# Buffer-reuse waits in the scan output stage's carried-state scaling on the Scalar and Vector engines

A Trainium2 kernel in raw Bass, reviewed for correctness before it was run.

## The reference

~~~python
import jax, jax.numpy as jnp
from jax import lax
import numpy as np
D_MODEL = 1024
BATCH = 1
SEQ = 1024
DEPTH = 1
GRID_W = 64
CTX_LEN = 256
LN_EPS = 1e-5
DEEPNORM_ALPHA = (2.0 * DEPTH) ** 0.25
DEEPNORM_BETA = (8.0 * DEPTH) ** -0.25
SSD_EXPAND = 2
D_INNER = SSD_EXPAND * D_MODEL
SSD_HEAD_DIM = 64
SSD_HEADS = D_INNER // SSD_HEAD_DIM
SSD_GROUPS = 4
SSD_STATE = 128
SSD_CHUNK = 128
CONV_W = 5
CONV_CH = D_INNER + 2 * SSD_GROUPS * SSD_STATE
ATTN_HEAD_DIM = 64
ATTN_Q_HEADS = 16
ATTN_KV_HEADS = 4
GQA_GROUP = ATTN_Q_HEADS // ATTN_KV_HEADS
ATTN_WIDTH = ATTN_Q_HEADS * ATTN_HEAD_DIM
KV_WIDTH = ATTN_KV_HEADS * ATTN_HEAD_DIM
WINDOW = 128
ATTN_BLOCK = 128
ATTN_SCALE = ATTN_HEAD_DIM ** -0.5
ROPE_BASE = 10000.0
ROPE_AXIS_DIM = ATTN_HEAD_DIM // 2
N_IN = D_INNER + CONV_CH + 2 * SSD_HEADS + ATTN_WIDTH + 2 * KV_WIDTH + 2 * D_MODEL
N_EXPERTS = 16
EXPERT_FF = 1024
CAPACITY_FACTOR = 2
kernel_name = "hybrid_ssd_swa_ecmoe_dit_block"
def layer_norm(x):
    xf = x.astype(jnp.float32)
    mu = jnp.mean(xf, -1, keepdims=True)
    var = jnp.mean(jnp.square(xf - mu), -1, keepdims=True)
    return ((xf - mu) * lax.rsqrt(var + LN_EPS)).astype(x.dtype)
def layer_norm_affine(x, g, b):
    xf = x.astype(jnp.float32)
    mu = jnp.mean(xf, -1, keepdims=True)
    var = jnp.mean(jnp.square(xf - mu), -1, keepdims=True)
    y = (xf - mu) * lax.rsqrt(var + LN_EPS) * g.astype(jnp.float32) + b.astype(jnp.float32)
    return y.astype(x.dtype)
def rms_norm(xf, g):
    return xf * lax.rsqrt(jnp.mean(jnp.square(xf), -1, keepdims=True) + LN_EPS) * g.astype(jnp.float32)
def modulate(h, shift, scale):
    return h * (1.0 + scale) + shift
def axial_rope(rows, dtype):
    row = jnp.repeat(jnp.arange(rows, dtype=jnp.float32), GRID_W)
    col = jnp.tile(jnp.arange(GRID_W, dtype=jnp.float32), rows)
    inv_freq = ROPE_BASE ** (-jnp.arange(0, ROPE_AXIS_DIM, 2, dtype=jnp.float32) / ROPE_AXIS_DIM)
    ang_r = row[:, None] * inv_freq[None, :]
    ang_c = col[:, None] * inv_freq[None, :]
    ang = jnp.concatenate([ang_r, ang_r, ang_c, ang_c], -1)
    return (jnp.cos(ang).astype(dtype)[None, :, None, :],
            jnp.sin(ang).astype(dtype)[None, :, None, :])
def apply_rope(x, cos, sin):
    x1, x2, x3, x4 = jnp.split(x, 4, axis=-1)
    rot = jnp.concatenate([-x2, x1, -x4, x3], -1)
    return x * cos + rot * sin
def split_projection(p):
    sizes = (D_INNER, CONV_CH, 2 * SSD_HEADS, ATTN_WIDTH, KV_WIDTH, KV_WIDTH, 2 * D_MODEL)
    points = []
    acc = 0
    for s in sizes[:-1]:
        acc += s
        points.append(acc)
    return jnp.split(p, points, axis=-1)
def depthwise_conv_centred(x, w, b):
    y = lax.conv_general_dilated(
        x, w[:, None, :], window_strides=(1,),
        padding=[(CONV_W // 2, CONV_W // 2)],
        dimension_numbers=("NWC", "WIO", "NWC"),
        feature_group_count=x.shape[-1])
    return y + b
def ssd_chunked(xdt, da, bm, cm, init_state):
    b, L, H, P = xdt.shape
    G, N = bm.shape[2], bm.shape[3]
    R = H // G
    Q = SSD_CHUNK
    nc = L // Q
    xdt = xdt.astype(jnp.float32).reshape(b, nc, Q, G, R, P)
    da = da.astype(jnp.float32).reshape(b, nc, Q, G, R)
    bm = bm.astype(jnp.float32).reshape(b, nc, Q, G, N)
    cm = cm.astype(jnp.float32).reshape(b, nc, Q, G, N)
    a_cum = jnp.cumsum(da, axis=2)
    seg = a_cum[:, :, :, None] - a_cum[:, :, None, :]
    lower = jnp.tril(jnp.ones((Q, Q), dtype=bool))[:, :, None, None]
    decay = jnp.exp(jnp.where(lower, seg, -jnp.inf))
    lmat = jnp.einsum("bcign,bcjgn->bcijg", cm, bm)[..., None] * decay
    y_diag = jnp.einsum("bcijgr,bcjgrp->bcigrp", lmat, xdt)
    decay_end = jnp.exp(a_cum[:, :, -1:] - a_cum)
    chunk_states = jnp.einsum("bcjgn,bcjgr,bcjgrp->bcgrpn", bm, decay_end, xdt)
    chunk_decay = jnp.exp(a_cum[:, :, -1])
    def step(s, inp):
        dec, st = inp
        return s * dec[..., None, None] + st, s
    init = init_state.astype(jnp.float32).reshape(b, G, R, P, N)
    final, s_prev = lax.scan(step, init, (jnp.moveaxis(chunk_decay, 1, 0),
                                          jnp.moveaxis(chunk_states, 1, 0)))
    s_prev = jnp.moveaxis(s_prev, 0, 1)
    y_off = jnp.einsum("bcign,bcigr,bcgrpn->bcigrp", cm, jnp.exp(a_cum), s_prev)
    y = (y_diag + y_off).reshape(b, L, H, P)
    return y, final.reshape(b, H, P, N)
def ssd_core(xbc, dt_raw, a_log, dt_bias, state_f, state_b):
    b, L, _ = xbc.shape
    xs, bm, cm = jnp.split(xbc, [D_INNER, D_INNER + SSD_GROUPS * SSD_STATE], axis=-1)
    xs = xs.reshape(b, L, SSD_HEADS, SSD_HEAD_DIM)
    bm = bm.reshape(b, L, SSD_GROUPS, SSD_STATE)
    cm = cm.reshape(b, L, SSD_GROUPS, SSD_STATE)
    dt = jax.nn.softplus(dt_raw.reshape(b, L, 2, SSD_HEADS).astype(jnp.float32)
                         + dt_bias.astype(jnp.float32))
    da = dt * (-jnp.exp(a_log.astype(jnp.float32)))
    xdt = xs.astype(jnp.float32)[:, :, None] * dt[..., None]
    y_f, fin_f = ssd_chunked(xdt[:, :, 0], da[:, :, 0], bm, cm, state_f)
    y_b, fin_b = ssd_chunked(jnp.flip(xdt[:, :, 1], 1), jnp.flip(da[:, :, 1], 1),
                             jnp.flip(bm, 1), jnp.flip(cm, 1), state_b)
    return y_f + jnp.flip(y_b, 1), xs, fin_f, fin_b
def ssd_output(y, xs, z, d_skip, norm_w):
    b, L = z.shape[:2]
    y = y + d_skip.astype(jnp.float32)[:, None] * xs.astype(jnp.float32)
    y = y.reshape(b, L, D_INNER) * jax.nn.silu(z.astype(jnp.float32))
    return rms_norm(y, norm_w).astype(z.dtype)
def windowed_attention(q, k, v, k_ctx, v_ctx, sink):
    b, L = q.shape[:2]
    nblk = L // ATTN_BLOCK
    span = ATTN_BLOCK + 2 * WINDOW
    kp = jnp.pad(k, ((0, 0), (WINDOW, WINDOW), (0, 0), (0, 0)))
    vp = jnp.pad(v, ((0, 0), (WINDOW, WINDOW), (0, 0), (0, 0)))
    qg = q.reshape(b, L, ATTN_KV_HEADS, GQA_GROUP, ATTN_HEAD_DIM) * ATTN_SCALE
    q_off = jnp.arange(ATTN_BLOCK)
    k_off = jnp.arange(span)
    rel = (k_off[None, :] - WINDOW) - q_off[:, None]
    s_sink = jnp.broadcast_to(
        sink.astype(jnp.float32).reshape(ATTN_KV_HEADS, GQA_GROUP, 1, 1),
        (b, ATTN_KV_HEADS, GQA_GROUP, ATTN_BLOCK, 1))
    def block(i):
        start = i * ATTN_BLOCK
        qb = lax.dynamic_slice_in_dim(qg, start, ATTN_BLOCK, axis=1)
        kb = lax.dynamic_slice_in_dim(kp, start, span, axis=1)
        vb = lax.dynamic_slice_in_dim(vp, start, span, axis=1)
        key_pos = start - WINDOW + k_off
        valid = (jnp.abs(rel) <= WINDOW) & ((key_pos >= 0) & (key_pos < L))[None, :]
        s_loc = jnp.einsum("bqkrd,bskd->bkrqs", qb, kb).astype(jnp.float32)
        s_loc = jnp.where(valid, s_loc, -jnp.inf)
        s_ctx = jnp.einsum("bqkrd,bskd->bkrqs", qb, k_ctx).astype(jnp.float32)
        p = jax.nn.softmax(jnp.concatenate([s_loc, s_ctx, s_sink], -1), axis=-1).astype(v.dtype)
        o = (jnp.einsum("bkrqs,bskd->bqkrd", p[..., :span], vb)
             + jnp.einsum("bkrqs,bskd->bqkrd", p[..., span:-1], v_ctx))
        return o.reshape(b, ATTN_BLOCK, ATTN_WIDTH)
    out = lax.map(block, jnp.arange(nblk))
    return jnp.moveaxis(out, 0, 1).reshape(b, L, ATTN_WIDTH)
def context_attention(q, k, v, sink):
    b, S = q.shape[:2]
    qg = q.reshape(b, S, ATTN_KV_HEADS, GQA_GROUP, ATTN_HEAD_DIM) * ATTN_SCALE
    s = jnp.einsum("bqkrd,bskd->bkrqs", qg, k).astype(jnp.float32)
    s_sink = jnp.broadcast_to(
        sink.astype(jnp.float32).reshape(ATTN_KV_HEADS, GQA_GROUP, 1, 1),
        (b, ATTN_KV_HEADS, GQA_GROUP, S, 1))
    p = jax.nn.softmax(jnp.concatenate([s, s_sink], -1), axis=-1)[..., :-1].astype(v.dtype)
    o = jnp.einsum("bkrqs,bskd->bqkrd", p, v)
    return o.reshape(b, S, ATTN_WIDTH)
def merge_branches(y_ssd, y_attn, gates, w_ssd_br, w_attn_br, w_o, b_o):
    g_ssd, g_attn = jnp.split(jax.nn.sigmoid(gates), 2, axis=-1)
    m = g_ssd * (y_ssd @ w_ssd_br) + g_attn * (y_attn @ w_attn_br)
    return m @ w_o + b_o
def token_mixer(h, hc, cos, sin, w_in, conv_w, conv_b, a_log, dt_bias, d_skip, ssd_norm_w,
                attn_sink, w_ssd_br, w_attn_br, w_o, b_o, with_ctx_out):
    b, L, _ = h.shape
    S = hc.shape[1]
    zc, xbcc, dtc, qc, kc, vc, gc = split_projection(hc @ w_in)
    xbcc = jax.nn.silu(depthwise_conv_centred(xbcc, conv_w, conv_b))
    zero = jnp.zeros((b, SSD_HEADS, SSD_HEAD_DIM, SSD_STATE), jnp.float32)
    yc_core, xsc, fin_f, fin_b = ssd_core(xbcc, dtc, a_log, dt_bias, zero, zero)
    kc = kc.reshape(b, S, ATTN_KV_HEADS, ATTN_HEAD_DIM)
    vc = vc.reshape(b, S, ATTN_KV_HEADS, ATTN_HEAD_DIM)
    z, xbc, dtr, q, k, v, g = split_projection(h @ w_in)
    xbc = jax.nn.silu(depthwise_conv_centred(xbc, conv_w, conv_b))
    y_core, xs, _, _ = ssd_core(xbc, dtr, a_log, dt_bias, fin_f, fin_b)
    y_ssd = ssd_output(y_core, xs, z, d_skip, ssd_norm_w)
    q = apply_rope(q.reshape(b, L, ATTN_Q_HEADS, ATTN_HEAD_DIM), cos, sin)
    k = apply_rope(k.reshape(b, L, ATTN_KV_HEADS, ATTN_HEAD_DIM), cos, sin)
    v = v.reshape(b, L, ATTN_KV_HEADS, ATTN_HEAD_DIM)
    y_attn = windowed_attention(q, k, v, kc, vc, attn_sink)
    y = merge_branches(y_ssd, y_attn, g, w_ssd_br, w_attn_br, w_o, b_o)
    yc = None
    if with_ctx_out:
        yc_ssd = ssd_output(yc_core, xsc, zc, d_skip, ssd_norm_w)
        yc_attn = context_attention(qc.reshape(b, S, ATTN_Q_HEADS, ATTN_HEAD_DIM), kc, vc, attn_sink)
        yc = merge_branches(yc_ssd, yc_attn, gc, w_ssd_br, w_attn_br, w_o, b_o)
    return y, yc
def expert_choice_ffn(h, w_router, w_gate_up, w_down):
    b, L, D = h.shape
    cap = CAPACITY_FACTOR * L // N_EXPERTS
    aff = jax.nn.softmax((h @ w_router).astype(jnp.float32), axis=-1)
    gate_vals, idx = lax.top_k(jnp.swapaxes(aff, 1, 2), cap)
    xs = jax.vmap(lambda hb, ib: hb[ib])(h, idx)
    gu = jnp.einsum("becd,edf->becf", xs, w_gate_up)
    g, u = jnp.split(gu, 2, axis=-1)
    ye = jnp.einsum("becf,efd->becd", jax.nn.silu(g) * u, w_down)
    ye = ye * gate_vals[..., None].astype(h.dtype)
    return jax.vmap(lambda ib, yb: jnp.zeros((L, D), h.dtype).at[ib.reshape(-1)].add(yb.reshape(-1, D)))(idx, ye)
def setup_inputs(seed: int = 0) -> dict:
    key = jax.random.key(seed)
    ks = jax.random.split(key, 26)
    f32 = jnp.float32
    def nrm(k, shape, scale):
        return jax.random.normal(k, shape, f32) * scale
    dt0 = jnp.exp(jax.random.uniform(ks[9], (DEPTH, 2, SSD_HEADS), f32,
                                     minval=np.log(1e-3), maxval=np.log(1e-1)))
    return {
        "x": nrm(ks[0], (BATCH, SEQ, D_MODEL), 1.0),
        "c": nrm(ks[1], (BATCH, D_MODEL), 1.0),
        "ctx": nrm(ks[2], (BATCH, CTX_LEN, D_MODEL), 1.0),
        "c_ctx": nrm(ks[3], (D_MODEL,), 1.0),
        "w_ada": nrm(ks[4], (DEPTH, D_MODEL, 6 * D_MODEL), 0.5 * D_MODEL ** -0.5),
        "b_ada": nrm(ks[5], (DEPTH, 6 * D_MODEL), 0.02),
        "w_in": nrm(ks[6], (DEPTH, D_MODEL, N_IN), D_MODEL ** -0.5),
        "conv_w": nrm(ks[7], (DEPTH, CONV_W, CONV_CH), CONV_W ** -0.5),
        "conv_b": nrm(ks[8], (DEPTH, CONV_CH), 0.02),
        "a_log": jnp.log(jax.random.uniform(ks[10], (DEPTH, 2, SSD_HEADS), f32, minval=1.0, maxval=16.0)),
        "dt_bias": dt0 + jnp.log(-jnp.expm1(-dt0)),
        "d_skip": 1.0 + nrm(ks[11], (DEPTH, SSD_HEADS), 0.1),
        "ssd_norm_w": 1.0 + nrm(ks[12], (DEPTH, D_INNER), 0.02),
        "attn_sink": nrm(ks[13], (DEPTH, ATTN_Q_HEADS), 0.5),
        "w_ssd_br": nrm(ks[14], (DEPTH, D_INNER, D_MODEL), DEEPNORM_BETA * D_INNER ** -0.5),
        "w_attn_br": nrm(ks[15], (DEPTH, ATTN_WIDTH, D_MODEL), DEEPNORM_BETA * ATTN_WIDTH ** -0.5),
        "w_o": nrm(ks[16], (DEPTH, D_MODEL, D_MODEL), DEEPNORM_BETA * D_MODEL ** -0.5),
        "b_o": nrm(ks[17], (DEPTH, D_MODEL), 0.02),
        "ln1_g": 1.0 + nrm(ks[18], (DEPTH, D_MODEL), 0.02),
        "ln1_b": nrm(ks[19], (DEPTH, D_MODEL), 0.02),
        "w_router": nrm(ks[20], (DEPTH, D_MODEL, N_EXPERTS), D_MODEL ** -0.5),
        "w_gate_up": nrm(ks[21], (DEPTH, N_EXPERTS, D_MODEL, 2 * EXPERT_FF), D_MODEL ** -0.5),
        "w_down": nrm(ks[22], (DEPTH, N_EXPERTS, EXPERT_FF, D_MODEL), DEEPNORM_BETA * EXPERT_FF ** -0.5),
        "ln2_g": 1.0 + nrm(ks[23], (DEPTH, D_MODEL), 0.02),
        "ln2_b": nrm(ks[24], (DEPTH, D_MODEL), 0.02),
    }
def reference(x, c, ctx, c_ctx, w_ada, b_ada, w_in, conv_w, conv_b, a_log, dt_bias, d_skip,
              ssd_norm_w, attn_sink, w_ssd_br, w_attn_br, w_o, b_o, ln1_g, ln1_b,
              w_router, w_gate_up, w_down, ln2_g, ln2_b):
    L = x.shape[1]
    rows = L // GRID_W
    cos, sin = axial_rope(rows, x.dtype)
    xc = ctx
    for l in range(DEPTH):
        last = l == DEPTH - 1
        mod = jax.nn.silu(c) @ w_ada[l] + b_ada[l]
        mod_c = jax.nn.silu(c_ctx) @ w_ada[l] + b_ada[l]
        sh1, sc1, g1, sh2, sc2, g2 = [m[:, None, :] for m in jnp.split(mod, 6, axis=-1)]
        csh1, csc1, cg1, csh2, csc2, cg2 = [m[None, None, :] for m in jnp.split(mod_c, 6, axis=-1)]
        h = modulate(layer_norm(x), sh1, sc1)
        hc = modulate(layer_norm(xc), csh1, csc1)
        y, yc = token_mixer(h, hc, cos, sin, w_in[l], conv_w[l], conv_b[l], a_log[l], dt_bias[l],
                            d_skip[l], ssd_norm_w[l], attn_sink[l], w_ssd_br[l], w_attn_br[l],
                            w_o[l], b_o[l], not last)
        x = layer_norm_affine(DEEPNORM_ALPHA * x + g1 * y, ln1_g[l], ln1_b[l])
        h = modulate(layer_norm(x), sh2, sc2)
        x = layer_norm_affine(DEEPNORM_ALPHA * x + g2 * expert_choice_ffn(h, w_router[l], w_gate_up[l], w_down[l]),
                              ln2_g[l], ln2_b[l])
        if not last:
            xc = layer_norm_affine(DEEPNORM_ALPHA * xc + cg1 * yc, ln1_g[l], ln1_b[l])
            hc = modulate(layer_norm(xc), csh2, csc2)
            xc = layer_norm_affine(DEEPNORM_ALPHA * xc + cg2 * expert_choice_ffn(hc, w_router[l], w_gate_up[l], w_down[l]),
                                   ln2_g[l], ln2_b[l])
    return x
_drawn_inputs = setup_inputs
def setup_inputs(seed=0):
    import zlib
    import numpy as np
    out = dict(_drawn_inputs(seed))
    spreads = {}
    factors = {'ctx': 8.0,
     'c_ctx': 7.171,
     'b_ada': 8.0,
     'conv_b': 8.0,
     'a_log': 2.875,
     'dt_bias': 3.77,
     'd_skip': 8.0,
     'ssd_norm_w': 64.0,
     'attn_sink': 28.624,
     'w_attn_br': 4.516,
     'b_o': 8.0,
     'ln1_g': 8.37,
     'ln1_b': 8.164,
     'ln2_g': 8.357,
     'ln2_b': 8.274,
     'w_router': 4.088,
     'w_gate_up': 3.796,
     'w_down': 3.792}
    for name, (base, spread) in spreads.items():
        noise = np.random.default_rng([zlib.crc32(name.encode()), seed]).standard_normal(out[name].shape)
        drawn = base * np.exp(spread * noise) if base else spread * noise
        out[name] = __import__('jax').numpy.asarray(drawn.astype(out[name].dtype))
    for name, factor in factors.items():
        out[name] = (out[name] * factor).astype(out[name].dtype)
    return out
~~~

## The kernel before

This version failed with a data race:

~~~text
RaceCondition: Single-core race (core 0)
WRITE(y_part) without proper synchronization with prior op READ(y_part) which is Pool instruction #189, but this WRITE is only synchronized with Pool instructions through #188.
Prior Instruction I-6051 :  PL TensorTensor wait:S[y_sum_step]>=1 out=[dt.float32@y_total_set:[[512, 128], [1, 512]]] in=[dt.float32@y_part_set:[[2048, 128], [1, 512]], dt.float32@y_pre_set:[[1024, 128], [1, 512]]] op=AluOpType.add  update:S[y_sum_step]++1
Current Instruction I-5557 : DVE TensorTensor wait:S[y_sum_step]>=1 out=[dt.float32@y_part_set:[[2048, 128], [1, 512]]] in=[dt.float32@y_off_ps_set:[[1024, 128], [1, 512]], dt.float32@y_tab_set+80:[[960, 128], [1, 8], [0, 64]]] op=AluOpType.mult  update:S[y_front_read]++1
~~~

Parts that the change does not touch are left out, as marked.

~~~python
from contextlib import ExitStack
import numpy as np
import concourse.bass as bass
from concourse import mybir
ALU = mybir.AluOpType
ACT = mybir.ActivationFunctionType
AX_X = mybir.AxisListType.X
F32 = mybir.dt.float32
F32R = mybir.dt.float32r
U32 = mybir.dt.uint32
ds = bass.ds
P = 128
D = 1024
KT = D // P
SEQ = 1024
CTX = 256
TOK = CTX + SEQ
NCHUNK = TOK // P
CCHUNK = CTX // P
LCHUNK = SEQ // P
D_INNER = 2048
GROUPS = 4
STATE = 128
CONV_W = 5
CONV_CH = D_INNER + 2 * GROUPS * STATE
HEADS = 32
HPG = HEADS // GROUPS
PDIM = 64
QH = 16
KVH = 4
HD = 64
GRID_W = 64
WINDOW = 128
FF = 1024
EXPERTS = 16
CAP = 2 * SEQ // EXPERTS
EPS = 1e-5
ALPHA = 2.0 ** 0.25
SCALE = HD ** -0.5
NEG = -1e30
# ... lines 41 to 47 left out
BLANK = WINDOW
KV_LAT0 = CTX + BLANK
KV_TOK = KV_LAT0 + SEQ + BLANK
def shape_constants():
# ... lines 52 to 70 left out
    return {
        "lanes": np.ascontiguousarray(np.tile(np.concatenate([-np.eye(4), -np.eye(4), np.eye(4), np.eye(4)]).astype(np.float32)[:, :, None],
# ... lines 73 to 80 left out
class Stage:
# ... lines 82 to 85 left out
    def sem(self, name):
        self.sems.append(self.nc.alloc_semaphore(name=name))
# ... lines 88 to 97 left out
    def scratch(self, name, shape):
        return self.nc.dram_tensor(name, shape, F32).ap()
def own(stack, nc, name, shape, dtype=F32):
    return stack.enter_context(nc.sbuf_tensor(name, shape, dtype))
def bank(stack, nc, name, shape, dtype=F32):
    return stack.enter_context(nc.psum_tensor(name, shape, dtype))
def adaln_stage(s, mod):
    nc = s.nc
    NB = 2 * D // 512
# ... lines 107 to 159 left out
def norm_stage(s, mod, hi, lo):
    nc = s.nc
    DONE = 2 * D
# ... lines 163 to 320 left out
def project_f_stage(s, hi, lo, xbcF, xbcT, qkH, qkL, gF):
    nc = s.nc
    NX, NQK, NG = CONV_CH // P, (QH + KVH) * HD // P, 2 * D // P
    NQ = QH * HD // P
    PAD = 2 + CTX + 4 + SEQ + 2
    W_OUT = PAD - 4
    with ExitStack() as st:
# ... lines 328 to 357 left out
        CS = CONV_W + 1
        wv = s.x["w_in"][0].rearrange("(k p) n -> p k n", p=P)
        NF = NX + NQK + NG
# ... lines 361 to 593 left out
def project_t_stage(s, hi, lo, zT, vT, dtT):
    nc = s.nc
    NZ, VW, DW = D_INNER // 512, KVH * HD, 2 * HEADS
    STAGED = 4
# ... lines 598 to 699 left out
def decay_stage(s, dtT, tabs, cumrow, logrow):
    nc = s.nc
    W = 2 * HEADS
    CUM, ECUM, DT, WX, DEC = range(5)
    FLOOR = 2.0 ** -26
    SERIES = [1.0 / (2 * n + 1) for n in range(8, 0, -1)]
    with ExitStack() as st:
# ... lines 707 to 725 left out
        with nc.Block() as block:
# ... lines 727 to 742 left out
            def _(dve):
# ... lines 744 to 749 left out
                V = nc.vector
# ... lines 751 to 822 left out
def states_stage(s, xbcT, tabs, before):
    nc = s.nc
    WX, DEC = range(2)
    XB = D_INNER + GROUPS * STATE
    PAIRS = [(n, CCHUNK - 1 - n if n < CCHUNK else NCHUNK + CCHUNK - 1 - n) for n in range(NCHUNK)]
# ... lines 828 to 857 left out
            @block.tensor
            def _(pe):
                for n, chunks in enumerate(PAIRS):
                    for d, c in enumerate(chunks):
                        pe.wait_ge(loaded[c], 32)
                        pe.wait_ge(xw_made, 2 * n + d + 1)
                        if n >= 1:
                            pe.wait_ge(made, 2 * n + d + 1)
                        for g in range(GROUPS):
                            mm = nc.tensor.matmul(add[:, d, 512 * g:512 * g + 512], xb[:, c, D_INNER + STATE * g:D_INNER + STATE * g + STATE],
                                                  xw[:, d, n % 2, 512 * g:512 * g + 512], start=True, stop=True)
                        mm.then_inc(added, 1)
            @block.vector
            def _(dve):
                dve.memset(state[:, :, 0, :], 0.0).then_inc(made, 2)
                for n, chunks in enumerate(PAIRS):
                    b = n % 2
                    for d, c in enumerate(chunks):
                        dve.wait_ge(made, 2 * n + d + 1)
                        dve.wait_ge(loaded[c], 32)
                        if n > CCHUNK:
                            dve.wait_ge(kept[d][1 - b], 16 * ((n - 1) // 2))
                        nc.vector.tensor_tensor(heads(state[:, d, 1 - b]), heads(state[:, d, b]), column(c, DEC, d), ALU.mult).then_inc(decayed, 1)
                        dve.wait_ge(decayed, 2 * n + d + 1)
                        dve.wait_ge(added, 2 * n + d + 1)
                        nc.vector.tensor_tensor(state[:, d, 1 - b], state[:, d, 1 - b], add[:, d], ALU.add).then_inc(made, 1)
            @block.scalar
            def _(act):
                for n in range(CCHUNK, NCHUNK):
                    for d, c in enumerate(PAIRS[n]):
                        act.wait_ge(made, 2 * n + d + 1)
                        act.dma_start(before[d, c - CCHUNK], state[:, d, n % 2]).then_inc(kept[d][n % 2], 16)
                for d in range(2):
                    for b in range(2):
                        act.wait_ge(kept[d][b], 16 * LCHUNK // 2)
def scan_output_stage(s, xbcT, xbcF, zT, tabs, cumrow, logrow, before, yT):
    nc = s.nc
    V = nc.vector
    G = GROUPS
    LANES = 4
    HALVES = HPG // LANES
    ROWS = 2 + 4 * LANES
    ONES = slice(0, 2)
    QUADS = HEADS // LANES
    NB = 3
    UNITS = LCHUNK * G
    ECUM, DT = 1, 2
    TI = 16 * 12
    with ExitStack() as st:
        sq = own(st, nc, "y_squares", [P, 3, P])
        diagonal = own(st, nc, "y_diagonal", [P, P])
        dskip = own(st, nc, "y_dskip", [P, HEADS])
        x, z = own(st, nc, "y_x", [P, NB, D_INNER]), own(st, nc, "y_z", [P, NB, D_INNER])
        bc = own(st, nc, "y_bc", [P, NB, 2, GROUPS, P])
        before_t = own(st, nc, "y_before", [P, NB, 2, D_INNER])
        tab = own(st, nc, "y_tab", [P, NB, 5, 2, HEADS])
        own_cum = own(st, nc, "y_own_cum", [P, NB, 2, QUADS, P], F32R)
        all_cum = own(st, nc, "y_all_cum", [P, 2, 2, HPG, P], F32R)
        decay = own(st, nc, "y_decay", [P, 2, HPG, P])
        gmat, gdump = own(st, nc, "y_gmat", [P, GROUPS, P]), own(st, nc, "y_gdump", [P, P])
        gdiag, coef = own(st, nc, "y_gdiag", [P, GROUPS]), own(st, nc, "y_coef", [P, 2, HEADS])
        part, pre = own(st, nc, "y_part", [P, 2, 2, 512]), own(st, nc, "y_pre", [P, 2, 512])
        skip, total = own(st, nc, "y_skip", [P, 2, 512]), own(st, nc, "y_total", [P, 512])
        y = own(st, nc, "y_y", [P, 2, D_INNER])
        g_ps = bank(st, nc, "y_g_ps", [P, GROUPS, P])
        arg_ps = bank(st, nc, "y_arg_ps", [P, HALVES, 2, LANES, P])
        off_ps, diag_ps = bank(st, nc, "y_off_ps", [P, 2, 512]), bank(st, nc, "y_diag_ps", [P, 512])
        const_in, own_blank, all_blank, own_ones, diag_made_const = (s.sem(f"y_{n}") for n in ("const_in", "own_blank", "all_blank", "own_ones", "diagonal_made"))
        tiles_in, rows_in = [s.sem(f"y_tiles_in{j}") for j in range(NB)], [s.sem(f"y_rows_in{j}") for j in range(2)]
        lanes_in = s.sem("y_lanes_in")
        g_made, g_kept, g_dumped, coef_step, coef_made = (s.sem(f"y_{n}") for n in ("g_made", "g_kept", "g_dumped", "coef_step", "coef_made"))
        args_made, merged, exps_made, w_made = (s.sem(f"y_{n}") for n in ("args_made", "merged", "exps_made", "w_made"))
        off_made, front_read, back_read, diag_made, diag_read = (s.sem(f"y_{n}") for n in ("off_made", "front_read", "back_read", "diag_made", "diag_read"))
        skip_made, sum_step, y_made, y_out, carrier = (s.sem(f"y_{n}") for n in ("skip_made", "sum_step", "y_made", "y_out", "carrier"))
        bf = xbcF.rearrange("(a g n) t -> n a g t", g=GROUPS, n=P)
        later = sq[:, 2, :].bitcast(U32).unsqueeze(1).to_broadcast([P, LANES, P])
        def heads(ap):
            return ap.rearrange("p (h q) -> p h q", q=PDIM)
        def spread(col):
            return col.unsqueeze(2).to_broadcast([P, HPG, PDIM])
        def where(u):
            return u // G, u % G, (u // G) % NB
        with nc.Block() as block:
            @block.sync
            def _(sp):
                def load_rows(u):
                    n, g, _ = where(u)
                    if u >= 2:
                        sp.wait_ge(args_made, HALVES * (u - 1))
                        sp.sem_inc(carrier, 1)
                    for d in range(2):
                        sp.dma_start(all_cum[ONES, u % 2, d].bitcast(F32),
                                     cumrow[n, :, HEADS * d + HPG * g:HEADS * d + HPG * g + HPG, :]).then_inc(rows_in[u % 2], 16)
                def load_tiles(n):
                    j = n % NB
                    if n >= NB:
                        sp.wait_ge(y_made, G * (n - NB + 1))
                        sp.sem_inc(carrier, 1)
                    at = slice(CTX + n * P, CTX + n * P + P)
                    for a in range(2):
                        sp.dma_start(bc[:, j, a], bf[:, D_INNER // 512 + a, :, at]).then_inc(tiles_in[j], 16)
                    for part_, (src, lane) in enumerate(((cumrow, 0), (cumrow, 1), (logrow, 0), (logrow, 1))):
                        row = 2 + LANES * part_
                        sp.dma_start(own_cum[row:row + LANES, j].rearrange("r d q i -> r (d q) i").bitcast(F32),
                                     src[n, lane].rearrange("(q r) i -> r q i", r=LANES)).then_inc(tiles_in[j], 16)
                    sp.dma_start(tab[:, j], tabs[CCHUNK + n].rearrange("p (k d h) -> p k d h", k=5, d=2)).then_inc(tiles_in[j], 16)
                    for d in range(2):
                        sp.dma_start(before_t[:, j, d], before[d, n]).then_inc(tiles_in[j], 16)
                    for half in range(2):
                        cols = slice(half * D_INNER // 2, half * D_INNER // 2 + D_INNER // 2)
                        sp.dma_start(x[:, j, cols], xbcT[at, cols]).then_inc(tiles_in[j], 16)
                    sp.dma_start(z[:, j], zT[n * P:n * P + P, :]).then_inc(tiles_in[j], 16)
                def store(n):
                    sp.wait_ge(y_made, G * n + G)
                    sp.sem_inc(carrier, 1)
                    sp.dma_start(yT[n * P:n * P + P, :], y[:, n % 2]).then_inc(y_out, 16)
                sp.dma_start(sq[:], s.squares.rearrange("p (a q) -> p a q", q=P)[:, 0:3, :]).then_inc(const_in, 16)
                sp.dma_start(dskip[:], s.x["d_skip"].to_broadcast([P, HEADS])).then_inc(const_in, 16)
                sp.wait_ge(all_blank, 1)
                for j in range(2):
                    sp.dma_start(all_cum[2:ROWS, j].rearrange("r d h i -> r (d h i)").bitcast(F32), s.lanes).then_inc(lanes_in, 16)
                    load_rows(j)
                for n in range(NB):
                    sp.wait_ge(own_ones, n + 1)
                    load_tiles(n)
                for u in range(2, UNITS):
                    load_rows(u)
                    if u % G == 2 and u // G >= 1:
                        if u // G + NB - 1 < LCHUNK:
                            load_tiles(u // G + NB - 1)
                        store(u // G - 1)
                store(LCHUNK - 1)
                sp.wait_ge(y_out, 16 * LCHUNK)
            @block.tensor
            def _(pe):
                def between(n):
                    j = n % NB
                    pe.wait_ge(tiles_in[j], TI * (n // NB) + TI)
                    if n >= 1:
                        pe.wait_ge(g_kept, n)
                    for k in range(G):
                        mm = nc.tensor.matmul(g_ps[:, k, :], bc[:, j, 0, k, :], bc[:, j, 1, k, :], start=True, stop=True)
                    mm.then_inc(g_made, 1)
                def exponents(u):
                    n, g, j = where(u)
                    pe.wait_ge(rows_in[u % 2], 32 * (u // 2) + 32)
                    for half in range(HALVES):
                        if u >= 1:
                            pe.wait_ge(exps_made, HALVES * (u - 1) + half + 1)
                        for d in range(2):
                            mm = nc.tensor.matmul(arg_ps[:, half, d], own_cum[:, j, d, HALVES * g + half, :],
                                                  all_cum[:, u % 2, d, LANES * half:LANES * half + LANES, :], start=True, stop=True)
                        mm.then_inc(args_made, 1)
                def carried(u):
                    n, g, j = where(u)
                    if u >= 1:
                        pe.wait_ge(front_read, u)
                        pe.wait_ge(back_read, u)
                    for d in range(2):
                        mm = nc.tensor.matmul(off_ps[:, d], bc[:, j, 1, g, :], before_t[:, j, d, 512 * g:512 * g + 512], start=True, stop=True)
                    mm.then_inc(off_made, 1)
                def inside(u):
                    n, g, j = where(u)
                    pe.wait_ge(w_made, u + 1)
                    if u >= 1:
                        pe.wait_ge(diag_read, u)
                    for h in range(HPG):
                        cols = slice(PDIM * h, PDIM * h + PDIM)
                        mm = nc.tensor.matmul(diag_ps[:, cols], decay[:, u % 2, h, :], x[:, j, 512 * g + PDIM * h:512 * g + PDIM * h + PDIM],
                                              start=True, stop=True)
                    mm.then_inc(diag_made, 1)
                pe.wait_ge(const_in, 32)
                pe.wait_ge(lanes_in, 32)
                between(0)
                exponents(0)
                for u in range(UNITS):
                    if u + 1 < UNITS:
                        if (u + 1) % G == 0:
                            between((u + 1) // G)
                        exponents(u + 1)
                    carried(u)
                    inside(u)
            @block.scalar
            def _(act):
                def keep_between(n):
                    act.wait_ge(g_made, n + 1)
                    if n >= 1:
                        act.wait_ge(w_made, G * n)
                        act.wait_ge(g_dumped, n)
                    nc.scalar.copy(gmat[:], g_ps[:]).then_inc(g_kept, 1)
                def exponentials(u):
                    if u >= 2:
                        act.wait_ge(diag_made, u - 1)
                    for half in range(HALVES):
                        act.wait_ge(merged, HALVES * u + half + 1)
                        nc.scalar.activation(decay[:, u % 2, LANES * half:LANES * half + LANES], arg_ps[:, half, 0], ACT.Exp).then_inc(exps_made, 1)
                def scale_back(u):
                    n, g, j = where(u)
                    act.wait_ge(off_made, u + 1)
                    if u >= 2:
                        act.wait_ge(sum_step, 2 * (u - 2) + 1)
                    for h in range(HPG):
                        cols = slice(PDIM * h, PDIM * h + PDIM)
                        col = HPG * g + h
                        ins = nc.scalar.activation(part[:, u % 2, 1, cols], off_ps[:, 1, cols], ACT.Copy, scale=tab[:, j, ECUM, 1, col:col + 1])
                    ins.then_inc(back_read, 1)
                keep_between(0)
                exponentials(0)
                for u in range(UNITS):
                    if u + 1 < UNITS:
                        if (u + 1) % G == 0:
                            keep_between((u + 1) // G)
                        exponentials(u + 1)
                    scale_back(u)
            @block.vector
            def _(dve):
                def merge(u):
                    for half in range(HALVES):
                        dve.wait_ge(args_made, HALVES * u + half + 1)
                        V.copy_predicated(arg_ps[:, half, 0], later, arg_ps[:, half, 1]).then_inc(merged, 1)
                def coefficients(n):
                    j = n % NB
                    dve.wait_ge(g_kept, n + 1)
                    for g in range(G):
                        V.tensor_tensor_reduce(gdump[:], gmat[:, g, :], diagonal[:], 1.0, NEG, ALU.add, ALU.max,
                                               gdiag[:, g:g + 1]).then_inc(coef_step, 1)
                        dve.wait_ge(coef_step, (G + 1) * n + g + 1)
                    V.sem_inc(g_dumped, 1)
                    if n >= 2:
                        dve.wait_ge(skip_made, G * (n - 1))
                    cof = coef[:, n % 2].rearrange("p (g h) -> p g h", g=G)
                    V.tensor_tensor(cof, tab[:, j, DT, 0].rearrange("p (g h) -> p g h", g=G),
                                    gdiag[:].unsqueeze(2).to_broadcast([P, G, HPG]), ALU.mult).then_inc(coef_step, 1)
                    dve.wait_ge(coef_step, (G + 1) * n + G + 1)
                    V.tensor_tensor(coef[:, n % 2], coef[:, n % 2], dskip[:], ALU.add).then_inc(coef_made, 1)
                def weigh(u):
                    n, g, j = where(u)
                    dve.wait_ge(exps_made, HALVES * u + HALVES)
                    V.tensor_tensor(decay[:, u % 2], decay[:, u % 2], gmat[:, g, :].unsqueeze(1).to_broadcast([P, HPG, P]),
                                    ALU.mult).then_inc(w_made, 1)
                def scale_front(u):
                    n, g, j = where(u)
                    dve.wait_ge(off_made, u + 1)
                    if u >= 2:
                        dve.wait_ge(sum_step, 2 * (u - 2) + 1)
                    V.tensor_tensor(heads(part[:, u % 2, 0]), heads(off_ps[:, 0]), spread(tab[:, j, ECUM, 0, HPG * g:HPG * g + HPG]),
                                    ALU.mult).then_inc(front_read, 1)
                def add_inside(u):
                    dve.wait_ge(diag_made, u + 1)
                    dve.wait_ge(skip_made, u + 1)
                    if u >= 2:
                        dve.wait_ge(sum_step, 2 * (u - 2) + 2)
                    V.tensor_tensor(pre[:, u % 2], diag_ps[:], skip[:, u % 2], ALU.add).then_inc(diag_read, 1)
                for j in range(NB):
                    V.memset(own_cum[:, j].bitcast(F32), 0.0).then_inc(own_blank, 1)
                    dve.wait_ge(own_blank, j + 1)
                    V.memset(own_cum[ONES, j].bitcast(F32), 1.0).then_inc(own_ones, 1)
                dve.wait_ge(const_in, 32)
                V.tensor_scalar(diagonal[:], sq[:, 0, :], -NEG, NEG, ALU.mult, ALU.add).then_inc(diag_made_const, 1)
                dve.wait_ge(diag_made_const, 1)
                dve.wait_ge(tiles_in[0], TI)
                merge(0)
                coefficients(0)
                weigh(0)
                for u in range(UNITS):
                    if u + 1 < UNITS:
                        n, g, j = where(u + 1)
                        if g == 0:
                            dve.wait_ge(tiles_in[j], TI * (n // NB) + TI)
                        merge(u + 1)
                    scale_front(u)
                    if u + 1 < UNITS:
                        if g == 0:
                            coefficients(n)
                        weigh(u + 1)
                    add_inside(u)
            @block.gpsimd
            def _(pool):
                def skipped(u):
                    n, g, j = where(u)
                    if g == 0:
                        pool.wait_ge(tiles_in[j], TI * (n // NB) + TI)
                        pool.wait_ge(coef_made, n + 1)
                    if u >= 2:
                        pool.wait_ge(diag_read, u - 1)
                    nc.gpsimd.tensor_tensor(heads(skip[:, u % 2]), heads(x[:, j, 512 * g:512 * g + 512]),
                                            spread(coef[:, n % 2, HPG * g:HPG * g + HPG]), ALU.mult).then_inc(skip_made, 1)
                def add_carried(u):
                    pool.wait_ge(front_read, u + 1)
                    pool.wait_ge(back_read, u + 1)
                    nc.gpsimd.tensor_tensor(part[:, u % 2, 0], part[:, u % 2, 0], part[:, u % 2, 1], ALU.add).then_inc(sum_step, 1)
                def finish(u):
                    n, g, j = where(u)
                    cols = slice(512 * g, 512 * g + 512)
                    pool.wait_ge(diag_read, u + 1)
                    pool.wait_ge(sum_step, 2 * u + 1)
                    if u >= 1:
                        pool.wait_ge(y_made, u)
                    nc.gpsimd.tensor_tensor(total[:], part[:, u % 2, 0], pre[:, u % 2], ALU.add).then_inc(sum_step, 1)
                    pool.wait_ge(sum_step, 2 * u + 2)
                    if g == 0 and n >= 2:
                        pool.wait_ge(y_out, 16 * (n - 1))
                    nc.gpsimd.tensor_tensor(y[:, n % 2, cols], total[:], z[:, j, cols], ALU.mult).then_inc(y_made, 1)
                nc.gpsimd.memset(all_cum[:].bitcast(F32), 0.0).then_inc(all_blank, 1)
                skipped(0)
                for u in range(UNITS):
                    if u + 1 < UNITS:
                        skipped(u + 1)
                    add_carried(u)
                    finish(u)
def attention_stage(s, qkH, qkL, vT, aF):
    nc = s.nc
    V = nc.vector
    KEYS = CTX + 3 * P
    NKT = KEYS // P
    PER_KV = QH // KVH
    G = KVH
    NV = KV_TOK // P
    TOP_HI, TOP_LO = HD, HD + 32
    ORDER = (0, 2, 1, 4, 3)
    EDGES = (2, 4)
    SKIPPED = ((0, CCHUNK), (LCHUNK - 1, NKT - 1))
    TILES = [(n, g, t) for n in range(LCHUNK) for g in range(G) for t in ORDER if (n, t) not in SKIPPED]
    FIRST = [TILES.index((n, 0, 0)) for n in range(LCHUNK)]
    LAST = len(TILES)
    ENDS = [T for T in range(LAST) if T + 1 == LAST or TILES[T + 1][1] != TILES[T][1]]
    LAG = 3
    PR, QB = 6, 3
    A0 = 256
    LEAD = 3
    VW = HD + 2
    INVERT, DIVIDE = 8, 12
    with ExitStack() as st:
        ident = own(st, nc, "a_ident", [P, P])
        sink, negsink = own(st, nc, "a_sink", [P, QH]), own(st, nc, "a_negsink", [P, QH])
        q1, q2 = own(st, nc, "a_q1", [P, QB, QH, P], F32R), own(st, nc, "a_q2", [P, QB, QH, P], F32R)
        k1 = own(st, nc, "a_k1", [P, KVH, KV_TOK], F32R)
        k2 = own(st, nc, "a_k2", [P, KVH, KV_TOK], F32R)
        v = own(st, nc, "a_v", [P, NV * KVH * VW + P - VW])
        mask, edge = own(st, nc, "a_mask", [P, 3, KEYS]), own(st, nc, "a_edge", [P, 2, P])
        masked = own(st, nc, "a_masked", [P, 2, KEYS])
        top, negtop = own(st, nc, "a_top", [P, QH]), own(st, nc, "a_negtop", [P, QH])
        sink_col, sunk = own(st, nc, "a_sink_col", [QH, 1]), own(st, nc, "a_sunk", [QH, P])
        sunk_spread = own(st, nc, "a_sunk_spread", [P, 2, QH])
        thi, tlo = own(st, nc, "a_thi", [QH, P], F32R), own(st, nc, "a_tlo", [QH, P], F32R)
        prob = own(st, nc, "a_prob", [P, PR, PER_KV, P])
        cols, inverse = own(st, nc, "a_cols", [P, 2, QH, P]), own(st, nc, "a_inverse", [HD, QH, P])
        sums, inv_sums = own(st, nc, "a_sums", [P, QH]), own(st, nc, "a_inv_sums", [P, QH])
        a_ps = bank(st, nc, "a_a_ps", [P, 2, 1024])
        b_ps = bank(st, nc, "a_b_ps", [P, 2, PER_KV, P])
        c_ps = bank(st, nc, "a_c_ps", [P, 2, PER_KV, P])
        tp = a_ps[0:QH, 0, 0:P]
        vraw = cols[:].rearrange("p b h q -> p (b h q)")[:, 0:NV * KVH * HD].rearrange("p (c d) -> p c d", d=HD)
        inv_rows = s.scratch("inv_rows", [P, QH])
        const_in, k2_ones, q2_blank, v_ones = (s.sem(f"a_{n}") for n in ("const_in", "k2_ones", "q2_blank", "v_ones"))
        v_in, v_laid = (s.sem(f"a_{n}") for n in ("v_in", "v_laid"))
        near_in, far_in = s.sem("a_near_in"), s.sem("a_far_in")
        q_in = [s.sem(f"a_q_in{j}") for j in range(QB)]
        scored, maxed, negated, turned = (s.sem(f"a_{n}") for n in ("scored", "maxed", "negated", "turned"))
        top_hi, top_lo, sunk_made, top_in = (s.sem(f"a_{n}") for n in ("top_hi", "top_lo", "sunk_made", "top_in"))
        b_made, b_masked, exps_made = (s.sem(f"a_{n}") for n in ("b_made", "b_masked", "exps_made"))
        tiles_summed, kept = s.sem("a_tiles_summed"), s.sem("a_kept")
        sums_in, with_sink, inverted, inv_out, inv_in = (s.sem(f"a_{n}") for n in ("sums_in", "with_sink", "inverted", "inv_out", "inv_in"))
        divided, cols_out, carrier, sp_carrier = (s.sem(f"a_{n}") for n in ("divided", "cols_out", "carrier", "sp_carrier"))
        def variant(m):
            return 0 if m == 0 else 2 if m == LCHUNK - 1 else 1
        def window(m):
            return CTX + m * P
        def key_cols(n, t):
            a = t * P if t < CCHUNK else window(n) + (t - CCHUNK) * P
            return slice(a, a + P)
        START = [None] + [FIRST[m - 1] - (LEAD if m > 1 else LEAD + NKT - 3) for m in range(1, LCHUNK)]
        HEADS_AT = {START[m] + h: (m, h) for m in range(1, LCHUNK) for h in range(QH)}
        TURNS_AT = {START[m] + QH + 1: m for m in range(1, LCHUNK)}
        def edges_before(T):
            return sum(t in EDGES for _, _, t in TILES[0:T])
        def values(part, c, g):
            a = (c * KVH + g) * VW
            return part[:, a:a + P]
        def columns(part, a, b):
            return part[:, 0:NV * KVH * VW].rearrange("p (c d) -> p c d", d=VW)[:, :, a:b]
        with nc.Block() as block:
            @block.sync
            def _(sp):
                kH = qkH[QH * HD:, :].rearrange("(g d) t -> d g t", d=HD)
                kL = qkL[QH * HD:, :].rearrange("(g d) t -> d g t", d=HD)
                qH = qkH[0:QH * HD, :].rearrange("(h d) t -> d h t", d=HD)
                qL = qkL[0:QH * HD, :].rearrange("(h d) t -> d h t", d=HD)
                low, high = slice(0, HD), slice(HD, P)
                def load_k(cols_, sem):
                    sp.dma_start(k1[low, :, cols_].bitcast(F32), kH[:, :, cols_]).then_inc(sem, 16)
                    sp.dma_start(k1[high, :, cols_].bitcast(F32), kH[:, :, cols_]).then_inc(sem, 16)
                    sp.dma_start(k2[low, :, cols_].bitcast(F32), kL[:, :, cols_]).then_inc(sem, 16)
                def load_q(m):
                    j, at = m % QB, slice(KV_LAT0 + m * P, KV_LAT0 + m * P + P)
                    if m >= QB:
                        sp.wait_ge(b_made, FIRST[m - QB + 1])
                        sp.sem_inc(sp_carrier, 1)
                        for row in (TOP_HI, TOP_LO):
                            sp.dma_start(q2[row:row + 1, j].bitcast(F32), s.masks[1:2, 0:QH // 2, 0:CTX]).then_inc(q_in[j], 16)
                    sp.dma_start(q1[low, j].bitcast(F32), qH[:, :, at]).then_inc(q_in[j], 16)
                    sp.dma_start(q1[high, j].bitcast(F32), qL[:, :, at]).then_inc(q_in[j], 16)
                    sp.dma_start(q2[low, j].bitcast(F32), qH[:, :, at]).then_inc(q_in[j], 16)
                def load_top(m):
                    sp.wait_ge(top_hi, m + 1)
                    sp.sem_inc(sp_carrier, 1)
                    sp.wait_ge(top_lo, m + 1)
                    sp.sem_inc(sp_carrier, 1)
                    if m < QB:
                        sp.wait_ge(q2_blank, m + 1)
                    sp.dma_start(q2[TOP_HI:TOP_HI + 1, m % QB].bitcast(F32), thi[:].bitcast(F32)).then_inc(top_in, 16)
                    sp.dma_start(q2[TOP_LO:TOP_LO + 1, m % QB].bitcast(F32), tlo[:].bitcast(F32)).then_inc(top_in, 16)
                    sp.wait_ge(sunk_made, m + 1)
                    sp.sem_inc(sp_carrier, 1)
                    sp.dma_start(sunk_spread[:, m % 2], sunk[:]).then_inc(top_in, 16)
                def gather_sums(n):
                    sp.wait_ge(kept, G * n + G)
                    sp.sem_inc(sp_carrier, 1)
                    if n >= 1:
                        sp.wait_ge(inverted, n)
                        sp.sem_inc(sp_carrier, 1)
                    sp.dma_start(sums[:], cols[HD:HD + 1, n % 2]).then_inc(sums_in, 16)
                def spread_inverse(n):
                    sp.wait_ge(inverted, n + 1)
                    sp.sem_inc(sp_carrier, 1)
                    sp.dma_start(inv_rows, inv_sums[:]).then_inc(inv_out, 16)
                    sp.wait_ge(inv_out, 16 * n + 16)
                    sp.sem_inc(sp_carrier, 1)
                    if n >= 1:
                        sp.wait_ge(divided, G * n)
                    sp.dma_start(inverse[:], inv_rows.rearrange("p h -> (p h)").rearrange("(o h q) -> o h q", o=1, q=P).to_broadcast([HD, QH, P])).then_inc(inv_in, 16)
                def store(n):
                    sp.wait_ge(divided, G * n + G)
                    sp.sem_inc(sp_carrier, 1)
                    sp.dma_start(aF[:, n * P:n * P + P].rearrange("(h d) t -> d h t", d=HD), cols[0:HD, n % 2]).then_inc(cols_out, 16)
                load_k(slice(0, KEYS), near_in)
                load_q(0)
                for j, m in enumerate((0, 1, LCHUNK - 1)):
                    sp.dma_start(mask[:, j], s.masks[m]).then_inc(const_in, 16)
                sp.dma_start(ident[:], s.squares[:, 0:P]).then_inc(const_in, 16)
                sp.dma_start(sink[:], s.x["attn_sink"].to_broadcast([P, QH])).then_inc(const_in, 16)
                sp.dma_start(sink_col[:], s.x["attn_sink"].rearrange("o h -> h o")).then_inc(const_in, 16)
                sp.dma_start(edge[:], s.edges[1].rearrange("p (e q) -> p e q", e=2)).then_inc(const_in, 16)
                sp.dma_start(vraw.rearrange("p (c g) d -> p c (g d)", g=KVH), vT.rearrange("(c p) n -> p c n", p=P)).then_inc(v_in, 16)
                load_k(slice(KEYS, KV_TOK), far_in)
# ... lines 1303 to 1319 left out
            CONSTS = 16 * 7
# ... lines 1321 to 1482 left out
            def _(pool):
                G_ = nc.gpsimd
# ... lines 1485 to 1487 left out
def branch_stage(s, yT, aF, gF, mF):
    nc = s.nc
    V = nc.vector
    HALF = SEQ // 2
    TILES = HALF // P
    KY, KA = D_INNER // P, QH * HD // P
    KW = KY + KA
    with ExitStack() as st:
# ... lines 1496 to 1520 left out
        FT = D // P
# ... lines 1522 to 1682 left out
def residual_stage(s, mod, mF, x1T, h2T, affT):
    nc = s.nc
    V = nc.vector
    B_O, G1, LN_G, LN_B, SC2, SH2 = range(6)
    with ExitStack() as st:
# ... lines 1688 to 1690 left out
        WP = D // 4
# ... lines 1692 to 1719 left out
        VS = 10
# ... lines 1721 to 1746 left out
        with nc.Block() as block:
# ... lines 1748 to 1891 left out
            def _(pool):
                G = nc.gpsimd
# ... lines 1894 to 1915 left out
def expert_stage(s, affT, h2T, moe):
    nc = s.nc
    V = nc.vector
    ROUNDS = CAP // 8
    RAW, SPLIT = 8, 4
    UP_TILES, DOWN_TILES = KT, FF * D // (P * 2048)
    TILES = UP_TILES + DOWN_TILES
    AHEAD = 3
    DKT = FF // P
    HALF = SEQ // 2
    PAIRS = EXPERTS // 2 - 1
    with ExitStack() as st:
# ... lines 1928 to 1973 left out
        LAST_DOWN = (PAIRS, UP_TILES + TILES)
        with nc.Block() as block:
# ... lines 1976 to 2114 left out
            def _(pe):
# ... lines 2116 to 2119 left out
                R = 2 * EXPERTS
# ... lines 2121 to 2212 left out
def output_stage(s, mod, x1T, moe):
    nc = s.nc
    V = nc.vector
    G2, LN_G, LN_B = range(3)
    with ExitStack() as st:
# ... lines 2218 to 2224 left out
        VS = 5
# ... lines 2226 to 2317 left out
NAMES = ["x", "c", "ctx", "c_ctx", "w_ada", "b_ada", "w_in", "conv_w", "conv_b", "a_log", "dt_bias", "d_skip",
         "ssd_norm_w", "attn_sink", "w_ssd_br", "w_attn_br", "w_o", "b_o", "ln1_g", "ln1_b",
         "w_router", "w_gate_up", "w_down", "ln2_g", "ln2_b"]
def kernel(**inputs):
# ... lines 2322 to 2325 left out
    for name in NAMES:
        a = np.ascontiguousarray(inputs[name])
        arrays[f"in_{name}"] = a
        tensors[name] = nc.dram_tensor(f"in_{name}", a.shape, mybir.dt.from_np(a.dtype), kind="ExternalInput").ap()
# ... lines 2330 to 2333 left out
    tensors["taps"] = nc.dram_tensor("in_taps", taps.shape, F32, kind="ExternalInput").ap()
    normw = np.ascontiguousarray(np.asarray(inputs["ssd_norm_w"]).reshape(D_INNER // P, P).T)
    arrays["in_normw"] = normw
    tensors["normw"] = nc.dram_tensor("in_normw", normw.shape, F32, kind="ExternalInput").ap()
    constants = {n: nc.inline_tensor(v, f"const_{n}").ap() for n, v in shape_constants().items()}
    out = nc.dram_tensor("out", (1, SEQ, D), F32, kind="ExternalOutput").ap()
# ... lines 2340 to 2343 left out
~~~

## The change

The scan output stage keeps two copies of `part`, which hold the forward and backward carried-state terms of a unit while the Pool engine adds them and combines them with `pre`. The change makes `scale_front` and `scale_back` of unit u wait until Pool has finished both of its `sum_step` instructions for unit u-2. Each copy is then refilled only after the sum into `total` has read it, which removes the reported race while keeping the two-deep overlap.

~~~diff
--- before.py
+++ after.py
@@ -1054,9 +1054,9 @@
                 def scale_back(u):
                     n, g, j = where(u)
                     act.wait_ge(off_made, u + 1)
                     if u >= 2:
-                        act.wait_ge(sum_step, 2 * (u - 2) + 1)
+                        act.wait_ge(sum_step, 2 * (u - 2) + 2)
                     for h in range(HPG):
                         cols = slice(PDIM * h, PDIM * h + PDIM)
                         col = HPG * g + h
                         ins = nc.scalar.activation(part[:, u % 2, 1, cols], off_ps[:, 1, cols], ACT.Copy, scale=tab[:, j, ECUM, 1, col:col + 1])
@@ -1098,9 +1098,9 @@
                 def scale_front(u):
                     n, g, j = where(u)
                     dve.wait_ge(off_made, u + 1)
                     if u >= 2:
-                        dve.wait_ge(sum_step, 2 * (u - 2) + 1)
+                        dve.wait_ge(sum_step, 2 * (u - 2) + 2)
                     V.tensor_tensor(heads(part[:, u % 2, 0]), heads(off_ps[:, 0]), spread(tab[:, j, ECUM, 0, HPG * g:HPG * g + HPG]),
                                     ALU.mult).then_inc(front_read, 1)
                 def add_inside(u):
                     dve.wait_ge(diag_made, u + 1)
~~~

## The check

The check is the build for the chip, then a run in the instruction-level simulator with its race detector on. The run must end, and the outputs must be finite and agree with the reference within bounds. The ways it can end:

A. it passes
B. a data race: two accesses to the same memory (SBUF, PSUM or DRAM) that nothing orders, a PSUM bank conflict among them
C. a semaphore race: a wait that different increments can meet, or an increment or clear that is not ordered with a wait and can change what the wait sees
D. deadlock or hang: instructions wait on each other for ever, whether the build finds the cycle, the simulator stops, or the run times out
E. NaN or inf turns up in an output or on the way
F. wrong values: finite, but they differ from the reference by more than the check allows
G. a read of memory that was never written or still holds another tile's data, or an access out of bounds
H. the build refuses the kernel: no space, an operand or instruction that the hardware rules do not allow, or a check of the builder such as low-precision accumulation
I. the chip stops the program with an error

## The review, before the run

**The changed waits.** `sum_step` has a single producer, Pool, in program order. `add_carried(u)` brings it to 2u+1, and the add into `total` in `finish(u)` brings it to 2u+2. That second add reads `part[:, u % 2, 0]`.

For u=2 the old threshold was 1, which is `add_carried(0)` only. The report shows exactly this: DVE held `S[y_sum_step]>=1` against Pool's add into `y_total`. The new threshold `2 * (u - 2) + 2` is 2 at u=2 and 60 at u=31, out of 64 increments. It covers the last reader of half 0.

Half 1 is read only by `add_carried`, so ACT's old wait already sufficed. The new one is merely stricter.

**Deadlock from the stricter waits.** `finish(u-2)` needs `diag_read >= u-1`, which is `add_inside(u-2)`. It also needs `front_read` and `back_read` of unit u-2. DVE and ACT issue all of these two trips before trip u.

The Pool work queued ahead is `skipped(u-1)`, needing `diag_read >= u-2`. At a chunk start it also needs `coef_made`, from DVE trip u-2 after `scale_front(u-2)`, whose only wait on Pool is for `finish(u-4)`. No cycle.

At u=4n+2, SP waits for `y_made` 4n before loading later rows. Unit 4n-1 does not need those rows.

**Other buffers, for trips the failing run never reached:**
- `pre`: rewritten after `sum_step` 2(u-2)+2, read by `finish(u-2)`. Safe.
- `skip`: rewritten after `diag_read` u-1, which is `add_inside(u-2)`. Safe.
- `total`: `pool.wait_ge(y_made, u)` covers the reuse; `sum_step` 2u+2 covers the read after write. Safe.
- `decay`: ACT waits for `diag_made` u-1, so `inside(u-2)` has read it; DVE waits for `exps_made`, PE for `w_made`. Safe.
- `gmat`: `keep_between(n)` waits for `w_made` G*n and `g_dumped` n, covering `weigh` and the diagonal reduction. Safe.
- `coef`: `skip_made` G*(n-1) covers all Pool readers of chunk n-2. `coef_step` advances five per chunk, matching `(G + 1) * n`. Safe.
- `all_cum`: `load_rows(u)` waits for `args_made` 2(u-1), the last read of unit u-2. `rows_in` gains 32 per unit and PE waits for 32*(u//2)+32. Safe.
- Tile slots: there are 2+4+1+2+2+1 = 12 DMAs, so `TI` = 192 is right. Reload waits for `y_made` G*(n-NB+1), and Pool's final multiply follows PE, DVE and ACT readers transitively. Safe.
- PSUM: 1 + 4 + 2 + 1 = 8 banks. ACT and DVE read different `off_ps` banks, and `carried` waits for both readers. `arg_ps` passes PE to DVE to ACT and back through `exps_made`. `diag_ps` is held by `diag_read`. The eight `start=True` matmuls write disjoint columns and accumulate nothing, so clearing the bank's bits is harmless. Safe.

**Place of least trust.** `y_out` is one semaphore for two buffers. `finish(4n)` waits for `16 * (n - 1)`, meaning `store(n-2)`. `store(n-1)` needs only `y_made` 4n and may be in flight by then. The Trainium skill's DMA page warns that partial completions of two DMAs sharing a semaphore can satisfy such a wait.

At n=2 the two stores are four units apart, sixteen Pool instructions over 512 columns. `store(0)` should therefore have landed long before. Both are issued from SP. A strict detector could still object.

**Values.** Operand orientation is consistent: B as stationary and C as moving gives `gmat[j, i]`; `decay[j, h, i]` against `x[j]` gives output rows i. The diagonal coefficient adds the forward `DT` term and `dskip`. The change touches no arithmetic. Shapes and instructions already passed the build and ran for units 0 and 1. The hidden later stages are untouched and cannot be confirmed here.

Chances: A 0.70, B 0.10, C 0.06, D 0.03, E 0.02, F 0.06, G 0.01, H 0.01, I 0.01.

Forecast: A

## The result

The version failed with a semaphore race.

~~~text
SemaphoreRace: SP (I-4123) increments semaphore 159:y_y_out from 16 to 32 and is not ordered after Pool (I-6146)'s wait for it >= 16, which can be met by SP (I-4090) (incremented it to 16) and also by this update: on hardware the wait may pass after either.
~~~

## The repair

A later version passed the same check. Against the failing version:

~~~diff
--- before.py
+++ after.py
@@ -922,19 +922,20 @@
         g_ps = bank(st, nc, "y_g_ps", [P, GROUPS, P])
         arg_ps = bank(st, nc, "y_arg_ps", [P, HALVES, 2, LANES, P])
         off_ps, diag_ps = bank(st, nc, "y_off_ps", [P, 2, 512]), bank(st, nc, "y_diag_ps", [P, 512])
         const_in, own_blank, all_blank, own_ones, diag_made_const = (s.sem(f"y_{n}") for n in ("const_in", "own_blank", "all_blank", "own_ones", "diagonal_made"))
         tiles_in, rows_in = [s.sem(f"y_tiles_in{j}") for j in range(NB)], [s.sem(f"y_rows_in{j}") for j in range(2)]
         lanes_in = s.sem("y_lanes_in")
         g_made, g_kept, g_dumped, coef_step, coef_made = (s.sem(f"y_{n}") for n in ("g_made", "g_kept", "g_dumped", "coef_step", "coef_made"))
         args_made, merged, exps_made, w_made = (s.sem(f"y_{n}") for n in ("args_made", "merged", "exps_made", "w_made"))
         off_made, front_read, back_read, diag_made, diag_read = (s.sem(f"y_{n}") for n in ("off_made", "front_read", "back_read", "diag_made", "diag_read"))
-        skip_made, sum_step, y_made, y_out, carrier = (s.sem(f"y_{n}") for n in ("skip_made", "sum_step", "y_made", "y_out", "carrier"))
+        skip_made, sum_step, y_made, carrier = (s.sem(f"y_{n}") for n in ("skip_made", "sum_step", "y_made", "carrier"))
+        y_out = [s.sem(f"y_y_out{j}") for j in range(2)]
         bf = xbcF.rearrange("(a g n) t -> n a g t", g=GROUPS, n=P)
         later = sq[:, 2, :].bitcast(U32).unsqueeze(1).to_broadcast([P, LANES, P])
         def heads(ap):
             return ap.rearrange("p (h q) -> p h q", q=PDIM)
         def spread(col):
             return col.unsqueeze(2).to_broadcast([P, HPG, PDIM])
         def where(u):
             return u // G, u % G, (u // G) % NB
         with nc.Block() as block:
@@ -964,36 +965,37 @@
                     for d in range(2):
                         sp.dma_start(before_t[:, j, d], before[d, n]).then_inc(tiles_in[j], 16)
                     for half in range(2):
                         cols = slice(half * D_INNER // 2, half * D_INNER // 2 + D_INNER // 2)
                         sp.dma_start(x[:, j, cols], xbcT[at, cols]).then_inc(tiles_in[j], 16)
                     sp.dma_start(z[:, j], zT[n * P:n * P + P, :]).then_inc(tiles_in[j], 16)
                 def store(n):
                     sp.wait_ge(y_made, G * n + G)
                     sp.sem_inc(carrier, 1)
-                    sp.dma_start(yT[n * P:n * P + P, :], y[:, n % 2]).then_inc(y_out, 16)
+                    sp.dma_start(yT[n * P:n * P + P, :], y[:, n % 2]).then_inc(y_out[n % 2], 16)
                 sp.dma_start(sq[:], s.squares.rearrange("p (a q) -> p a q", q=P)[:, 0:3, :]).then_inc(const_in, 16)
                 sp.dma_start(dskip[:], s.x["d_skip"].to_broadcast([P, HEADS])).then_inc(const_in, 16)
                 sp.wait_ge(all_blank, 1)
                 for j in range(2):
                     sp.dma_start(all_cum[2:ROWS, j].rearrange("r d h i -> r (d h i)").bitcast(F32), s.lanes).then_inc(lanes_in, 16)
                     load_rows(j)
                 for n in range(NB):
                     sp.wait_ge(own_ones, n + 1)
                     load_tiles(n)
                 for u in range(2, UNITS):
                     load_rows(u)
                     if u % G == 2 and u // G >= 1:
                         if u // G + NB - 1 < LCHUNK:
                             load_tiles(u // G + NB - 1)
                         store(u // G - 1)
                 store(LCHUNK - 1)
-                sp.wait_ge(y_out, 16 * LCHUNK)
+                for j in range(2):
+                    sp.wait_ge(y_out[j], 16 * LCHUNK // 2)
             @block.tensor
             def _(pe):
                 def between(n):
                     j = n % NB
                     pe.wait_ge(tiles_in[j], TI * (n // NB) + TI)
                     if n >= 1:
                         pe.wait_ge(g_kept, n)
                     for k in range(G):
                         mm = nc.tensor.matmul(g_ps[:, k, :], bc[:, j, 0, k, :], bc[:, j, 1, k, :], start=True, stop=True)
@@ -1150,19 +1152,19 @@
                     n, g, j = where(u)
                     cols = slice(512 * g, 512 * g + 512)
                     pool.wait_ge(diag_read, u + 1)
                     pool.wait_ge(sum_step, 2 * u + 1)
                     if u >= 1:
                         pool.wait_ge(y_made, u)
                     nc.gpsimd.tensor_tensor(total[:], part[:, u % 2, 0], pre[:, u % 2], ALU.add).then_inc(sum_step, 1)
                     pool.wait_ge(sum_step, 2 * u + 2)
                     if g == 0 and n >= 2:
-                        pool.wait_ge(y_out, 16 * (n - 1))
+                        pool.wait_ge(y_out[n % 2], 16 * (n // 2))
                     nc.gpsimd.tensor_tensor(y[:, n % 2, cols], total[:], z[:, j, cols], ALU.mult).then_inc(y_made, 1)
                 nc.gpsimd.memset(all_cum[:].bitcast(F32), 0.0).then_inc(all_blank, 1)
                 skipped(0)
                 for u in range(UNITS):
                     if u + 1 < UNITS:
                         skipped(u + 1)
                     add_carried(u)
                     finish(u)
 def attention_stage(s, qkH, qkL, vT, aF):
~~~

## Why

**The fault.** `y` has two slots, `y[:, n % 2]`, but all its stores report to one semaphore:

`sp.dma_start(yT[n * P:n * P + P, :], y[:, n % 2]).then_inc(y_out, 16)`

Before the first column block of each chunk from n = 2 on, Pool waits on that shared count:

`pool.wait_ge(y_out, 16 * (n - 1))`

The intended meaning is that `store(n-2)`, the last reader of the slot about to be rewritten, has finished. The count does not say which store supplied it.

**The order of events.** Only `store` increments `y_out`. The increment to 16 in the message is therefore the first store, `store(0)`, and the one from 16 to 32 is `store(1)`. A Pool threshold of 16 means `16 * (n - 1)` = 16, so n = 2, g = 0, u = 8: the wait inside `finish(8)`.

SP issues `store(1)` in its trip u = 10. The waits of that trip, which ask for at least as much as the same waits in earlier trips, are:
- `load_rows(10)` needs `args_made` 18, which is `exponents(8)` on PE;
- `load_tiles(4)` needs `y_made` 4*(4-3+1) = 8;
- `store(1)` itself needs `y_made` 4*1+4 = 8.

`y_made` reaches 8 with the final multiply of `finish(7)`. Pool runs that before `skipped(9)`, `add_carried(8)` and `finish(8)`. None of SP's waits requires Pool to have passed the `y_out` wait in `finish(8)`. `store(1)` can therefore raise `y_out` while Pool is still waiting for 16, and either store's increments can meet the wait. That is what the tool reports.

The same pattern holds for later chunks: at chunk n, `store(n-1)` itself waits for `y_made` 4n, which `finish(4n-1)` supplies, and the `load_rows(4n+2)` ahead of it waits for `exponents(4n)`; neither needs Pool to have passed the wait in `finish(4n)`.

**The part played by the change.** The faulty lines were already in the earlier version. That run stopped at a DVE write waiting for `y_sum_step` 1, which is 2*(u-2)+1 at u = 2, long before unit 8. With the new thresholds the `y_part` report is gone. The repair leaves those thresholds alone and passes.

**The repair.** `y_out` becomes one semaphore per slot. Two lines do the work:
- `store` increments `y_out[n % 2]`;
- Pool waits for `y_out[n % 2]` at `16 * (n // 2)`.

At n = 2 Pool waits for 16 on `y_out[0]`, which only `store(0)` can supply. The next increment there is `store(2)`. It needs `y_made` 12, so `finish(11)`, which follows the wait of `finish(8)` in Pool's own order. At n = 3, `16 * (3 // 2)` = 16 on `y_out[1]` is `store(1)`; at n = 7, 48 is stores 1, 3 and 5.

This is a cure, since the threshold now names exactly the stores that read that slot. The final loop waiting for `16 * LCHUNK // 2` = 64 on each slot, and the split of the `s.sem` declaration, only follow from having two semaphores.

**Not settled.** No run shows whether raising the ACT wait in `scale_back` was needed. By the code it was not, because only `add_carried` reads half 1 of `part`.

## On a chip

Harm is possible on a chip; how often is not shown. By the Trainium skill's DMA page each engine adds to the semaphore as its own share lands, so early increments of `store(1)` could complete the 16 while one engine of `store(0)` is unfinished; Pool would then overwrite `y[:, 0]` while it is still being read, and chunk 0 of `yT` could come out wrong. This rests on that page and the code; no chip run is shown.

## The review in hindsight

The review found the cause and then forecast A. Under its place of least trust it wrote that `store(n-1)` "needs only `y_made` 4n and may be in flight by then", and it recalled that two transfers sharing a semaphore can satisfy such a wait. That is the reported fault, yet C received 0.06.

The step that went wrong is "`store(0)` should therefore have landed long before. Both are issued from SP." Here an estimate of elapsed time stood in for an ordering, and issue from one engine was taken to reduce the risk, although it does not order completions.

Working the numbers for n = 2 would have closed the question. `store(1)` needs `y_made` 8, which `finish(7)` gives, and the `y_out` wait sits later, in `finish(8)`. No line orders the increment after the wait.

The "four units apart" compares thresholds 4 and 8, not guaranteed issue times. The code also offered a contrast: `tiles_in`, `rows_in` and `kept[d][n % 2]` already keep one semaphore per slot, and `y_out` did not.

The runs contradict nothing else in its analysis: the new `sum_step` thresholds did clear the `y_part` race, and the version that then changed only `y_out` passed.

## What to carry to other kernels

For each wait on a DMA semaphore, find the first transfer beyond the awaited count that increments it and ask which line stops that transfer from being issued before the wait has passed. If no line does, and none makes its issuer wait first for the counted transfers, the wait can pass too early. One semaphore per buffer slot, counting only that slot's transfers, was the remedy here; the same question has to be asked again of each new semaphore. Distance in time and issue from one engine do not order completions. When a repair clears an early race report, treat the trips beyond the old stopping point as unchecked, unchanged lines included.
